# Transformer block with gated attention branches, cross attention and feed-forward network

A Trainium2 kernel in raw Bass, and a series of changes to it. Each change is traced through the code, then its result is given.

The kernel runs one transformer block over 512 tokens: two self-attention branches merged through gates, an output projection, cross attention to `mem` and a gated feed-forward network. Weights arrive as 496 tiles through the four slots of `raw`. The scalar engine copies each tile to `w_hi`, the vector engine puts the remainder in `w_lo`, and the tensor engine multiplies both, counted by `hi_done`, `lo_done` and `unit_done`. Most weight products go to the two `acc` banks, which the vector engine empties and counts with `acc_free`. SBUF regions opened in `ExitStack` scopes are reused by later tensors, so loads into them are ordered by semaphore waits.

## The inputs

The reference program's inputs, by name, type and shape:

~~~text
x: float32 [1, 512, 2048]
mem: float32 [1, 256, 2048]
positions: int32 [1, 512]
norm_mix_g: float32 [1, 2048]
w_in: float32 [1, 2048, 4608]
sinks: float32 [1, 16]
w_branch_a: float32 [1, 1024, 2048]
w_branch_b: float32 [1, 1024, 2048]
w_gate: float32 [1, 2048, 4096]
b_gate: float32 [1, 4096]
w_out: float32 [1, 2048, 2048]
norm_cross_g: float32 [1, 2048]
norm_mem_g: float32 [1, 2048]
w_xq: float32 [1, 2048, 512]
w_xkv: float32 [1, 2048, 1024]
w_xo: float32 [1, 512, 2048]
norm_ffn_g: float32 [1, 2048]
w_gu: float32 [1, 2048, 11264]
w_down: float32 [1, 5632, 2048]
final_norm_g: float32 [2048]
~~~

## The kernel

This version passes the check below. Parts that the changes do not touch are left out, as marked.

~~~python
import numpy as np
from contextlib import ExitStack, contextmanager
import concourse.bass as bass
from concourse import mybir
P = 128
D = 2048
S = 512
KT = D // P
HD = 64
HALF = HD // 2
SWA_HEADS, SWA_KV = D // 128, D // 128 // 4
SWA_W, KV_W = SWA_HEADS * HD, SWA_KV * HD
SB_W = (D // 128) * HD
PAIRS = SB_W // P
MIX_KT = SB_W // P
NM = 256
XH, XD = 4, 128
FFN = -(-8 * D // 768) * 256
UK = 8
RING = 4
AHEAD = RING - 1
GROUP = 4
GROUPS = FFN // P // GROUP
X_TILES = 2
CHUNK = 64
EPS = 1e-6
NEG = -1e30
ROPE_THETA = 10000.0
QT = S // P
U_SB = 0
U_DB = U_SB + PAIRS * 6
U_SWA = U_DB + KT * 3
U_DA = U_SWA + 4 * 2 + PAIRS * 2
U_OUT = U_DA + KT * 3
U_X = U_OUT + KT * 2
U_XO = U_X + 3 * XH * 2
U_FFN = U_XO + KT // 2
FFN_UNITS = GROUP * 4 + KT // 2
UNITS = U_FFN + GROUPS * FFN_UNITS
A_DB = PAIRS * 4
A_SWA = A_DB + KT * 2
A_DA = A_SWA + 4 + PAIRS
A_OUT = A_DA + KT * 2
A_X = A_OUT + KT * 2
A_XO = A_X + 3 * XH + 2
A_FFN = A_XO + KT
A_END = A_FFN + GROUPS * (GROUP * 2 + KT)
G_MIX, G_CROSS, G_MEM, G_FFN, G_FINAL = (KT * n for n in range(5))
B_GATE = 5 * KT
SINK = B_GATE + 2 * KT
PARAMS = SINK + SWA_HEADS // 2
DUOS = PAIRS // 2
SWA_STEPS = 2 * DUOS
SHIFTED = QT - 1
FILLERS = (4, 6, 3, 3)
ROPED = ("k0", "q0", "q1", "q2", "q3", "q4", "k1", "q5", "q6", "q7")
ROPED_FOR = tuple(max(ROPED.index(f"q{2 * d + 1}"), ROPED.index(f"k{2 * d // 4}")) + 1 for d in range(DUOS))
ROTATED = ((3, 4), (5, 6), (8, 9))
SB_OFF = (0, 512, 1024, 896)
SB_LEN = tuple(S - P * j for j in range(QT))
SB_COLS = sum(SB_LEN)
ROUND = float(3 << 22)
TWO_PI = (6.28125, 0.0019350051879882812, float(2 * np.pi - 6.28125 - 0.0019350051879882812))
PI_DOWN = 3.1415925
MERGED_EARLY = 6
class Tally:
    def __init__(self, n=0):
        self.n, self.loops = n, []
    def at(self, k=0):
        v = self.n + k
        for i, stride in self.loops:
            v = i * stride + v
        return v
    def add(self, k=1):
        self.n += k
@contextmanager
def repeat(eng, times, strides):
    with eng.Fori(0, times) as i:
        began = [(t, t.n, s) for t, s in strides]
        for t, s in strides:
            t.loops.append((i, s))
        yield i
        for t, n, s in began:
            assert t.n - n == s, (t.n - n, s)
            t.n = n + s * times
            t.loops.pop()
def block_kernel(nc, w, xT, xN, memT, params, rope_const, pos, out):
    F32, F32R, BF16, I32 = mybir.dt.float32, mybir.dt.float32r, mybir.dt.bfloat16, mybir.dt.int32
    ALU, ACT, AX = mybir.AluOpType, mybir.ActivationFunctionType, mybir.AxisListType
    ctx = ExitStack()
    with ctx:
        def sb(name, shape, dt, stack=ctx):
            return stack.enter_context(nc.sbuf_tensor(name, shape, dt))
        def sem(name):
            return ctx.enter_context(nc.semaphore(name))
# ... lines 96 to 132 left out
        with ExitStack() as a:
            cos_t = sb("cos_t", [P, S], F32, a)
            sin_t = sb("sin_t", [P, S], F32, a)
            ka = sb("ka", [P, S], F32, a)
            va = sb("va", [P, QT + SHIFTED, KV_W], F32, a)
            qa = sb("qa", [P, 8 * P], F32, a)
            pr = [sb(f"pr{n}", [P, 8, P], F32, a) for n in range(2)]
            stat_a = sb("stat_a", [P, 2, 6, 8], F32, a)
        mem_stat = sb("mem_stat", [P, NM], F32)
        qx = sb("qx", [P, XH, S], F32)
        with ExitStack() as a:
            mem = sb("mem", [P, KT, NM], F32, a)
        with ExitStack() as a:
            kx = sb("kx", [P, XH, NM], F32, a)
            vx = sb("vx", [P, 2, XH * XD], F32, a)
            s_x = sb("s_x", [P, 4, NM], F32, a)
            pt_x = sb("pt_x", [P, 2, S], F32, a)
        with ExitStack() as a:
            gt = sb("gt", [P, S], F32, a)
            sg = sb("sg", [P, S], F32, a)
        va_t = tuple(pr[0][:, 4 * n:4 * n + 4, :].rearrange("p a b -> p (a b)") for n in range(2))
        pos_t = qa[:, 0:S]
        gate_b, gate_a = (scaled, vt), (pos_t, rb)
        diag = sq_sum
        square_tmp = (gt, sg)
        acc = [ctx.enter_context(nc.psum_tensor(f"acc{n}", [P, S], F32)) for n in range(2)]
        ps = [ctx.enter_context(nc.psum_tensor(f"ps{n}", [P, 3 * S], F32)) for n in range(2)]
        raw_in = [sem(f"raw_in{n}") for n in range(RING)]
        hi_done, lo_done = sem("hi_done"), sem("lo_done")
        unit_done = sem("unit_done")
        half_done = sem("half_done")
        acc_free = sem("acc_free")
        par_in, pos_in, mem_in = sem("par_in"), sem("pos_in"), sem("mem_in")
        x_in = [sem(f"x_in{n}") for n in range(KT // X_TILES)]
        const_ready, const_r_ready = sem("const_ready"), sem("const_r_ready")
        x_tokens_in = sem("x_tokens_in")
        token_squared, diag_ready, rstd_in = sem("token_squared"), sem("diag_ready"), sem("rstd_in")
        h_hi, h_lo = sem("h_hi"), sem("h_lo")
        mg_hi, mg_lo = sem("mg_hi"), sem("mg_lo")
        mem_hi, mem_lo = sem("mem_hi"), sem("mem_lo")
        cross_squared, cross_summed = sem("cross_squared"), sem("cross_summed")
        squared, squares_added = sem("squared"), sem("squares_added")
        sq_ready, sq_done = sem("sq_ready"), sem("sq_done")
        stat_done, std_ready, rstd_ready = sem("stat_done"), sem("std_ready"), sem("rstd_ready")
        z_done, t_done, pv_done = sem("z_done"), sem("t_done"), sem("pv_done")
        zb_ready, lb_ready, p_ready = sem("zb_ready"), sem("lb_ready"), sem("p_ready")
        soft_ready = sem("soft_ready")
        p_hi_done, p_lo_done = sem("p_hi_done"), sem("p_lo_done")
        u_ready, a_ready, a_hi_done, a_lo_done = (sem(n) for n in ("u_ready", "a_ready", "a_hi_done", "a_lo_done"))
        o_hi_done = sem("o_hi_done")
        ps_free = sem("ps_free")
        qk_hi_done, qk_lo_done = sem("qk_hi_done"), sem("qk_lo_done")
        tr_done, v_hi_done, va_ready = sem("tr_done"), sem("v_hi_done"), sem("va_ready")
        sig_ready, mix_ready = sem("sig_ready"), sem("mix_ready")
        ang_ready, trig_ready = sem("ang_ready"), sem("trig_ready")
        rot_ready, qa_ready = sem("rot_ready"), sem("qa_ready")
# ... lines 189 to 194 left out
        def act_tile(k):
            return act_hi[:, k, :], act_lo[:, k, :]
        def hc_tile(k):
            return act_tile(k) if k < UK else (act2_hi[:, k - UK, :], act2_lo[:, k - UK, :])
        def o_tile(k):
            return o_hi[:, k, :], o_lo[:, k, :]
        def act2_tile(k):
            return act2_hi[:, k, :], act2_lo[:, k, :]
        mem_hi_v = act_hi[:, UK:KT, :].rearrange("p a (b n) -> p (a b) n", n=NM)
        mem_lo_v = act_lo[:, UK:KT, :].rearrange("p a (b n) -> p (a b) n", n=NM)
        def mem_tile(k):
            return mem_hi_v[:, k, :], mem_lo_v[:, k, :]
        def f(ap):
            return ap.bitcast(F32)
        def swa_rows(d, hf, n):
            rows, bank = slice(HD * n, HD * n + HD), slice(S * n, S * (n + 1))
            return (rows, slice(2 * d, 2 * d + 2), slice(2 * P * hf, 2 * P * (hf + 1))), (rows, bank)
        block = ctx.enter_context(nc.Block())
        @block.sync
        def _(sp):
            sp.dma_start(raw[:, 0, :], w[0, :, :]).then_inc(raw_in[0], 16)
            for c in range(KT // X_TILES):
                part = slice(X_TILES * c, X_TILES * (c + 1))
                sp.dma_start(x[:, part, :], xT[:, part, :]).then_inc(x_in[c], 16)
                if c == 0:
                    for s in (1, 2):
                        sp.dma_start(raw[:, s, :], w[s, :, :]).then_inc(raw_in[s], 16)
            sp.dma_start(raw[:, 3, :], w[3, :, :]).then_inc(raw_in[3], 16)
            with sp.Fori(1, UNITS // RING) as i:
                for s in range(RING):
                    sp.wait_ge(lo_done, i * RING + (s - RING + 1))
                    sp.dma_start(raw[:, s, :], w[i * RING + s, :, :]).then_inc(raw_in[s], 16)
            for m in range(KT):
                sp.wait_ge(out_ready, m + 1)
                sp.dma_start(out[m, :, :], x[:, m, :]).then_inc(stored, 16)
            sp.wait_ge(stored, 16 * KT)
        @block.gpsimd
        def _(pool):
            step = Tally()
            def link(ins):
                ins.then_inc(sq_ready, 1)
                step.add()
                pool.wait_ge(sq_ready, step.at())
            link(nc.gpsimd.memset(ident[:], 0.0))
            link(nc.gpsimd.affine_select(out=ident[:], in_=ident[:], compare_op=ALU.not_equal, fill=1.0,
                                         base=0, pattern=[[-1, P]], channel_multiplier=1))
            nc.gpsimd.memset(ones[:], 1.0).then_inc(const_ready, 1)
            nc.gpsimd.memset(eps_t[:], EPS).then_inc(const_ready, 1)
            link(nc.gpsimd.memset(zb[0][:, 0:P], 1.0))
            nc.gpsimd.affine_select(out=zb[0][:, 0:P], in_=zb[0][:, 0:P], compare_op=ALU.is_gt, fill=0.0,
                                    base=0, pattern=[[-1, P]], channel_multiplier=1).then_inc(const_ready, 1)
            link(nc.gpsimd.memset(sb_mask[:], 0.0))
            for j in range(QT):
                d = sb_mask[:, SB_OFF[j]:SB_OFF[j] + P]
                last = nc.gpsimd.affine_select(out=d, in_=d, compare_op=ALU.is_gt, fill=NEG, base=0,
                                               pattern=[[1, P]], channel_multiplier=-1)
            last.then_inc(const_ready, 1)
            def squares(tile, tmp, total):
                link(nc.gpsimd.tensor_tensor(tmp, tile, tile, ALU.mult))
                link(nc.gpsimd.tensor_tensor(total, total, tmp, ALU.add))
            pool.wait_ge(mem_in, 16)
            link(nc.gpsimd.memset(mem_stat[:], 0.0))
            with repeat(pool, KT, [(step, 2)]) as m:
                squares(mem[:, m, :], rstd[:, 0:NM], mem_stat[:])
            nc.gpsimd.tensor_copy(mem_stat[:, 0:1], mem_stat[:, 0:1]).then_inc(sq_done, 1)
            pool.wait_ge(acc_free, A_OUT + KT + 1)
            link(nc.gpsimd.memset(sq_sum[:], 0.0))
            with repeat(pool, KT, [(step, 2)]) as m:
                pool.wait_ge(acc_free, m + (A_OUT + KT + 1))
                squares(x[:, m, :], rstd[:], sq_sum[:])
            nc.gpsimd.tensor_copy(sq_sum[:, 0:1], sq_sum[:, 0:1]).then_inc(sq_done, 1)
            pool.wait_ge(acc_free, A_XO + 1)
            link(nc.gpsimd.memset(sq_sum[:], 0.0))
            for m in range(KT):
                pool.wait_ge(cross_squared, m + 1)
                nc.gpsimd.tensor_tensor(sq_sum[:], sq_sum[:], square_tmp[m % 2][:], ALU.add)\
                    .then_inc(cross_summed, 1)
                pool.wait_ge(cross_summed, m + 1)
        @block.scalar
        def _(act):
            act.dma_start(par[:], params).then_inc(par_in, 16)
            hd, step, pair, out_no, tr = Tally(), Tally(), Tally(), Tally(), Tally()
            def link(ins):
                ins.then_inc(act_step, 1)
                step.add()
                act.wait_ge(act_step, step.at())
            converted = Tally()
            def convert():
                s = converted.n % RING
                loop = [(i, st // RING) for i, st in converted.loops]
                turn = converted.n // RING + 1
                for i, st in loop:
                    turn = i * st + turn
                act.wait_ge(raw_in[s], turn * 16)
                if converted.loops or converted.n >= RING:
                    act.wait_ge(unit_done, converted.at(1 - RING))
                nc.scalar.activation(w_hi[:, s, :], raw[:, s, :], ACT.Copy).then_inc(hi_done, 1)
                converted.add()
            def units(n=1):
                for _ in range(n):
                    convert()
            def token_square(t):
                act.wait_ge(x_tokens_in, 16 * QT)
                nc.scalar.activation(x_tokens[:, t, :], x_tokens[:, t, :], ACT.Square,
                                     accum_out=token_stat[:, 0, t:t + 1]).then_inc(token_squared, 1)
            nc.scalar.preload_act_table_set("sqrt_and_others")
            convert()
            act.wait_ge(par_in, 16)
            for m in range(KT):
                if m % X_TILES == 0:
                    act.wait_ge(x_in[m // X_TILES], 16)
                nc.scalar.activation(act_hi[:, m, :], x[:, m, :], ACT.Copy,
                                     scale=par[:, G_MIX + m:G_MIX + m + 1]).then_inc(h_hi, 1)
                if m == X_TILES - 1:
                    units(2)
                if m >= KT - QT:
                    t = m - (KT - QT)
                    act.dma_start(x_tokens[:, t, :], xN[:, t, :]).then_inc(x_tokens_in, 16)
            units(2)
            for t in range(QT):
                token_square(t)
            act.wait_ge(token_squared, QT)
            act.wait_ge(const_ready, 4)
            nc.scalar.activation(token_stat[:, 1, :], token_stat[:, 0, :], ACT.Sqrt, bias=eps_t[:, 0:1],
                                 scale=1.0 / D).then_inc(std_ready, 1)
            units(2)
            def std(n, bank, dst, width):
                act.wait_ge(stat_done, n)
                nc.scalar.activation(dst[:, 0:width], bank[:, 0:width], ACT.Sqrt, bias=eps_t[:, 0:1],
                                     scale=1.0 / D).then_inc(std_ready, 1)
            def soft_exp(par_):
                act.wait_ge(zb_ready, hd.at(1 + par_))
                link(nc.scalar.activation(pf[par_][:], zb[par_][:], ACT.Abs))
                link(nc.scalar.activation(pf[par_][:], pf[par_][:], ACT.Exp, scale=-1.0))
            def soft_ln(par_):
                nc.scalar.activation(pf[par_][:], pf[par_][:], ACT.Ln, bias=1.0).then_inc(soft_ready, 1)
# ... lines 331 to 336 left out
            def p_high(par_):
                act.wait_ge(p_ready, hd.at(1 + par_))
                nc.scalar.activation(pa_hi[par_][:], pf[par_][:], ACT.Copy).then_inc(p_hi_done, 1)
            def a_high(par_):
                act.wait_ge(u_ready, hd.at(1 + par_))
                nc.scalar.activation(pf[par_][:], zb[par_][:], ACT.Exp).then_inc(a_ready, 1)
                act.wait_ge(a_ready, hd.at(1 + par_))
                nc.scalar.activation(pa_hi[par_][:], pf[par_][:], ACT.Copy).then_inc(a_hi_done, 1)
            def o_high(par_):
                act.wait_ge(pv_done, hd.at(1 + par_))
                rows = slice(HD * par_, HD * par_ + HD)
                nc.scalar.activation(o_hi[rows, pair.at(), :], ps[par_][rows, 0:S], ACT.Copy)\
                    .then_inc(o_hi_done, 1)
            def read_out():
                act.wait_ge(acc_free, out_no.at(1))
                out_no.add()
            def qk_high(dst):
                read_out()
                nc.scalar.activation(dst[:], scaled[:], ACT.Copy).then_inc(qk_hi_done, 1)
            def v_high():
                act.wait_ge(tr_done, tr.at(1))
                nc.scalar.activation(v_hi[:], acc[1][:], ACT.Copy).then_inc(v_hi_done, 1)
                tr.add()
                out_no.add()
# ... lines 361 to 389 left out
            def sigmoid(tile, column):
                read_out()
                nc.scalar.activation(tile[:], tile[:], ACT.Sigmoid, bias=par[:, bass.ds(column, 1)])\
                    .then_inc(sig_ready, 1)
            def gates(gate_tiles, first, merge=lambda first, n: None):
                def turn(m):
                    units(2)
                    out_no.add(2)
                    for b in range(2):
                        units(2)
                        sigmoid(gate_tiles[b], m + (b + 2 + first))
                nc.scalar.preload_act_table_set("sigmoid_and_others")
                with repeat(act, (KT // 2 - 1) // 2, [(converted, 12), (out_no, 8)]) as i:
                    turn(i * 4)
                    turn(i * 4 + 2)
                turn(KT - 4)
                merge(0, MERGED_EARLY)
                units()
                merge(MERGED_EARLY, KT - 2 - MERGED_EARLY)
                units()
                out_no.add(2)
                merge(KT - 2, 2)
# ... lines 412 to 427 left out
            act.wait_ge(ps_free, 2 + 2 * PAIRS)
            act.dma_start(pos_t.bitcast(I32), pos).then_inc(pos_in, 16)
            gates(gate_b, B_GATE + KT)
            act.wait_ge(ang_ready, 1)
# ... lines 432 to 434 left out
            def rotate(r):
                act.wait_ge(unit_done, U_SWA + 6 + 2 * r)
                if r:
                    act.wait_ge(qa_ready, r)
# ... lines 439 to 452 left out
            def swa_pt(d, hf):
                act.wait_ge(ptr_done, 2 * d + hf + 1)
                nc.scalar.activation(pr[hf][:], ps[hf][:, 0:2 * S].rearrange("p (b k) -> p b k", b=8), ACT.Copy)\
                    .then_inc(pt_ready, 1)
# ... lines 457 to 482 left out
                    units()
                swa_o(d, 1)
                if FILLERS[d] > 4:
                    units()
                    rotate(7)
                    units()
            for b in range(2):
                sigmoid(gate_a[b], B_GATE + b)
            swa.n, hd.n = SWA_STEPS, 2 * PAIRS + SWA_STEPS
            def merged_high(first, n):
                act.wait_ge(unit_done, U_OUT - 2)
                for m in range(first, first + n):
                    act.wait_ge(mix_ready, m + 1)
                    nc.scalar.activation(act_hi[:, m, :], merged[:, m, :], ACT.Copy).then_inc(mg_hi, 1)
            gates(gate_a, B_GATE, merged_high)
            act.wait_ge(unit_done, U_OUT)
            for c in range(KT // X_TILES):
                part = slice(X_TILES * c, X_TILES * (c + 1))
                act.dma_start(x[:, part, :], xT[:, part, :]).then_inc(x_in[c], 16)
            act.dma_start(mem[:], memT).then_inc(mem_in, 16)
            with repeat(act, KT // 4, [(converted, 4)]):
                units(4)
            out_no.add(KT)
            def x_high(dst, m, gain):
                read_out()
                nc.scalar.activation(dst, x[:, m, :], ACT.Copy, scale=par[:, bass.ds(m + gain, 1)])\
                    .then_inc(h_hi, 1)
            for half, dst in ((0, act_hi), (1, act2_hi)):
                with repeat(act, 2, [(converted, 4), (out_no, 4)]) as i:
                    for b in range(4):
                        units()
                        x_high(dst[:, i * 4 + b, :], i * 4 + (b + UK * half), G_CROSS)
            act.wait_ge(unit_done, U_X)
            act.wait_ge(mem_in, 16)
            def mem_high(first, n):
                for m in range(first, first + n):
                    nc.scalar.activation(mem_hi_v[:, m, :], mem[:, m, :], ACT.Copy,
                                         scale=par[:, G_MEM + m:G_MEM + m + 1]).then_inc(mem_hi, 1)
            mem_high(0, KT // 2)
# ... lines 522 to 541 left out
            def x_o(h):
                act.wait_ge(pv_done, hd.at(1))
                nc.scalar.activation(act2_hi[:, h, :], ps[h % 2][:, 2 * S:3 * S], ACT.Copy).then_inc(o_hi_done, 1)
                hd.add()
# ... lines 546 to 549 left out
            for h in range(1, XH - 1):
# ... lines 551 to 553 left out
                units()
            act.wait_ge(unit_done, U_XO)
            x_o(0)
            x_o(1)
# ... lines 558 to 562 left out
            for n in range(KT // 2):
                units()
                for m in (2 * n, 2 * n + 1):
# ... lines 566 to 568 left out
                    nc.scalar.activation(square_tmp[m % 2][:], x[:, m, :], ACT.Square).then_inc(cross_squared, 1)
            def hidden(t, first=False):
                if first:
                    units()
# ... lines 573 to 582 left out
            def final_square(m):
# ... lines 584 to 586 left out
                nc.scalar.activation(square_tmp[m % 2][:] if m else sq_sum[:], x[:, m, :], ACT.Square)\
                    .then_inc(squared, 1)
            def ffn(first=0, last=False):
                with repeat(act, GROUP - first, [(converted, 4), (out_no, 2)]) as t:
                    hidden(t + first)
# ... lines 592 to 609 left out
        def _(dve):
            hd, step, pair, out_no, tr, sig = Tally(), Tally(), Tally(), Tally(), Tally(), Tally()
            converted, swa, hid = Tally(), Tally(), Tally()
            def link(ins):
                ins.then_inc(dve_step, 1)
                step.add()
                dve.wait_ge(dve_step, step.at())
            def units(n=1):
                for _ in range(n):
                    s = converted.n % RING
                    dve.wait_ge(hi_done, converted.at(1))
                    nc.vector.tensor_tensor(w_lo[:, s, :], raw[:, s, :], f(w_hi[:, s, :]), ALU.subtract)\
                        .then_inc(lo_done, 1)
                    converted.add()
            def output():
                a = acc[out_no.n % 2]
                out_no.add()
                return a
            unit = Tally()
            def rstd_of(n, dst, width):
                dve.wait_ge(std_ready, n)
                nc.vector.reciprocal(dst[:, 0:width], dst[:, 0:width]).then_inc(rstd_ready, 1)
                dve.wait_ge(rstd_ready, n)
            def scale_out(dst, k=2):
                unit.add(k)
                dve.wait_ge(unit_done, unit.at())
                nc.vector.tensor_tensor(dst, output()[:], rstd[:], ALU.mult).then_inc(acc_free, 1)
            nc.vector.memset(stat_x[:, 2, :], 0.0).then_inc(hid_lo, 1)
            for n in range(2):
                nc.vector.memset(stat_x[:, n, :], 0.0).then_inc(ps_free, 1)
            dve.wait_ge(const_ready, 4)
            nc.vector.tensor_copy(ones_r[:], ones[:]).then_inc(const_r_ready, 1)
            nc.vector.tensor_copy(tri_r[:], zb[0][:, 0:P]).then_inc(const_r_ready, 1)
            units(1)
            h = Tally()
            def x_low(dst, hi, m, gain):
                dve.wait_ge(h_hi, h.at(1))
                nc.vector.scalar_tensor_tensor(dst, x[:, m, :], par[:, bass.ds(m + gain, 1)], f(hi),
                                               ALU.mult, ALU.subtract).then_inc(h_lo, 1)
                h.add()
            for m in range(KT):
                x_low(act_lo[:, m, :], act_hi[:, m, :], m, G_MIX)
                if m == X_TILES - 1:
                    units(2)
            units(2)
            dve.wait_ge(std_ready, 1)
            nc.vector.reciprocal(token_stat[:, 2, :], token_stat[:, 1, :]).then_inc(rstd_ready, 1)
            dve.wait_ge(rstd_ready, 1)
            for t in range(QT):
                last = nc.vector.tensor_scalar(diag[:, P * t:P * (t + 1)], ident[:], token_stat[:, 2, t:t + 1], None,
                                               ALU.mult)
            last.then_inc(diag_ready, 1)
            units(2)
            def z_out(n):
                dve.wait_ge(z_done, hd.at(1 + n))
                nc.vector.scalar_tensor_tensor(zb[n][:], ps[n][:, 0:SB_COLS], HD ** -0.5, sb_mask[:],
                                               ALU.mult, ALU.add).then_inc(zb_ready, 1)
            def softplus(n):
                dve.wait_ge(soft_ready, hd.at(1 + n))
                nc.vector.scalar_tensor_tensor(pf[n][:], zb[n][:], 0.0, pf[n][:], ALU.max, ALU.add)\
                    .then_inc(p_ready, 1)
            def log_beta(n):
                dve.wait_ge(p_ready, hd.at(1 + n))
                nc.vector.tensor_tensor(zb[n][:], zb[n][:], pf[n][:], ALU.subtract).then_inc(lb_ready, 1)
            def p_low(n):
                dve.wait_ge(p_hi_done, hd.at(1 + n))
                nc.vector.tensor_tensor(pa_lo[n][:], pf[n][:], f(pa_hi[n][:]), ALU.subtract)\
                    .then_inc(p_lo_done, 1)
            def tail(n):
                dve.wait_ge(t_done, hd.at(1 + n))
                nc.vector.tensor_tensor(zb[n][:], zb[n][:], ps[n][:, 0:SB_COLS], ALU.subtract)\
                    .then_inc(u_ready, 1)
            def a_low(n):
                dve.wait_ge(a_hi_done, hd.at(1 + n))
                nc.vector.tensor_tensor(pa_lo[n][:], pf[n][:], f(pa_hi[n][:]), ALU.subtract)\
                    .then_inc(a_lo_done, 1)
            def o_low(n):
                dve.wait_ge(o_hi_done, hd.at(1 + n))
                rows = slice(HD * n, HD * n + HD)
                nc.vector.tensor_tensor(o_lo[rows, pair.at(), :], ps[n][rows, 0:S], f(o_hi[rows, pair.at(), :]),
                                        ALU.subtract).then_inc(ps_free, 1)
            qk = Tally()
            def qk_scale():
                dve.wait_ge(qk_lo_done, qk.at())
                scale_out(scaled[:])
            def qk_low(hi, lo):
                dve.wait_ge(qk_hi_done, qk.at(1))
                nc.vector.tensor_tensor(lo[:], scaled[:], f(hi[:]), ALU.subtract).then_inc(qk_lo_done, 1)
                qk.add()
            def qk_out(hi, lo):
                qk_scale()
                qk_low(hi, lo)
# ... lines 702 to 747 left out
            unit.add(4)
            dve.wait_ge(unit_done, unit.at())
            nc.vector.tensor_tensor(scaled[:], ps[1][:, 0:S], rstd[:], ALU.mult).then_inc(acc_free, 1)
            out_no.add()
# ... lines 752 to 764 left out
            def gates(gate_tiles, first_pass):
                def branches(m, last=False):
                    for b in range(2):
                        if last and b:
                            merged_low(MERGED_EARLY, KT - 2 - MERGED_EARLY)
                        g = gate_tiles[b][:]
                        units()
                        unit.add()
                        dve.wait_ge(unit_done, unit.at())
                        dve.wait_ge(sig_ready, sig.at(1))
                        sig.add()
                        dst = merged[:, m + b, :]
                        nc.vector.tensor_tensor(dst if first_pass else g, output()[:], g, ALU.mult)\
                            .then_inc(acc_free, 1)
                        if not first_pass:
                            dve.wait_ge(acc_free, out_no.at())
                            nc.vector.tensor_tensor(dst, dst, g, ALU.add).then_inc(mix_ready, 1)
                            mixed.add()
                def next_gates():
                    for b in range(2):
                        units(2)
                        if not first_pass and b == 0:
                            dve.wait_ge(mix_ready, mixed.at())
                        scale_out(gate_tiles[b][:])
                moves = [(converted, 12), (unit, 12), (out_no, 8), (sig, 4)]
                with repeat(dve, (KT // 2 - 1) // 2, moves + ([] if first_pass else [(mixed, 4)])) as i:
                    for n in range(2):
                        branches(i * 4 + 2 * n)
                        next_gates()
                branches(KT - 4)
                next_gates()
                if not first_pass:
                    merged_low(0, MERGED_EARLY)
                branches(KT - 2, not first_pass)
                if not first_pass:
                    merged_low(KT - 2, 2)
            def merged_low(first, n):
                for m in range(first, first + n):
                    dve.wait_ge(mg_hi, m + 1)
# ... lines 804 to 819 left out
            def rope(r):
                unit.add(2)
                dve.wait_ge(unit_done, unit.at())
                if r:
                    dve.wait_ge(qa_ready, r)
                dve.wait_ge(rot_ready, r + 1)
                def chunks(t):
                    return t[:].rearrange("p (c q) -> p c q", q=CHUNK)
# ... lines 828 to 835 left out
            def v_out(n, width, dst):
                dve.wait_ge(tr_done, tr.at(1))
                nc.vector.tensor_copy(dst, output()[:].rearrange("p (a b) -> p a b", b=width)).then_inc(acc_free, 1)
                tr.add()
# ... lines 840 to 923 left out
            def add_out(m):
                nc.vector.tensor_tensor(x[:, m, :], x[:, m, :], output()[:], ALU.add).then_inc(acc_free, 1)
            for m in range(KT):
                if m % X_TILES == 0:
                    dve.wait_ge(x_in[m // X_TILES], 32)
                units()
                unit.add()
                dve.wait_ge(unit_done, unit.at())
                add_out(m)
            for half, hi, lo in ((0, act_hi, act_lo), (1, act2_hi, act2_lo)):
                with repeat(dve, 2, [(converted, 4), (unit, 4), (out_no, 4), (h, 4)]) as i:
                    for b in range(4):
                        units()
                        unit.add()
                        dve.wait_ge(unit_done, unit.at())
                        add_out(i * 4 + (b + UK * half))
                        x_low(lo[:, i * 4 + b, :], hi[:, i * 4 + b, :], i * 4 + (b + UK * half), G_CROSS)
            def mem_low(first, n):
                for m in range(first, first + n):
                    dve.wait_ge(mem_hi, m + 1)
# ... lines 944 to 952 left out
            def kv_out(dst):
                unit.add(2)
                dve.wait_ge(unit_done, unit.at())
                nc.vector.tensor_tensor(dst, output()[:, 0:NM], mem_stat[:], ALU.mult).then_inc(acc_free, 1)
            rstd_of(3, mem_stat, NM)
# ... lines 958 to 1008 left out
            for m in range(KT):
                if m % 2 == 0:
                    units()
                dve.wait_ge(half_done if m % 2 == 0 else unit_done, unit.at(1 - (0 if m % 2 else U_XO)))
                add_out(m)
                if m:
# ... lines 1015 to 1018 left out
            half = Tally(KT // 2)
            def hidden(t, first=False):
                if first:
                    units()
# ... lines 1023 to 1033 left out
                unit.add(2)
                dve.wait_ge(unit_done, unit.at())
                nc.vector.tensor_tensor(gt[:], gt[:], output()[:], ALU.mult).then_inc(acc_free, 1)
                dve.wait_ge(hid_hi, hid.at(1))
# ... lines 1038 to 1040 left out
            def add_final_square(m):
                if 1 <= m < KT - 1:
# ... lines 1043 to 1045 left out
                    nc.vector.tensor_tensor(sq_sum[:], sq_sum[:], square_tmp[m % 2][:], ALU.add)\
                        .then_inc(squares_added, 1)
            def ffn(first=0, last=False):
                with repeat(dve, GROUP - first, [(converted, 4), (unit, 4), (out_no, 2), (sig, 1), (step, 2),
                                                 (hid, 1)]) as t:
                    hidden(t + first)
                def down(m, split):
# ... lines 1053 to 1056 left out
                    if last:
                        add_final_square(m - 1)
                    dve.wait_ge(unit_done, unit.at(1))
                    add_out(m + 1)
                    if last:
# ... lines 1062 to 1083 left out
        def _(pe):
            u, out_no, hd, tr, swa = Tally(), Tally(), Tally(), Tally(), Tally()
            half, hid = Tally(), Tally()
            def output():
# ... lines 1088 to 1091 left out
                return a
            def unit(dst, tiles, start, stop, arrive=None):
                s = u.n % RING
                pe.wait_ge(lo_done, u.at(1))
                for k, (ah, al) in enumerate(tiles):
                    if arrive:
# ... lines 1098 to 1101 left out
                    last = nc.tensor.matmul(dst, wl, ah, start=False, stop=stop and k == UK - 1)
                last.then_inc(unit_done, 1)
                u.add()
            def two_outputs(ready=None, value=None):
                s = u.n % RING
                pe.wait_ge(lo_done, u.at(1))
                order = [(n, k) for n in range(2) for k in range(GROUP)]
                if ready:
# ... lines 1110 to 1113 left out
                for n, k in order:
# ... lines 1115 to 1123 left out
                    if k == GROUP - 1:
                        last.then_inc(unit_done if n else half_done, 1)
                u.add()
            def panel(tile, width=S, arrive=None):
                dst = output()[:, 0:width]
                for n in range(2):
                    unit(dst, [tile(UK * n + k) for k in range(UK)], n == 0, n == 1,
                         arrive and (lambda k, n=n: arrive(UK * n + k)))
            def stat(n, ready, value, bank, src, width):
                pe.wait_ge(ready, value)
                nc.tensor.matmul(bank[:, 0:width], ones[:], src[:, 0:width], start=True, stop=True)\
                    .then_inc(stat_done, 1)
# ... lines 1136 to 1208 left out
            for ks in (range(X_TILES), *(range(k, k + 1) for k in range(X_TILES, UK))):
                for n in range(3):
                    pe.wait_ge(lo_done, n + 1)
                    for k in ks:
                        pe.wait_ge(h_lo, k + 1)
# ... lines 1214 to 1217 left out
                    if ks[-1] == UK - 1:
                        last.then_inc(unit_done, 1)
            u.add(3)
            out_no.add(3)
# ... lines 1222 to 1231 left out
            def gates(o_written, late):
                def branches():
                    for b in range(2):
                        unit(output()[:], [o_tile(k) for k in range(UK)], True, True,
                             (lambda k: (ps_free, 2 + o_written - (0 if k >= UK - late else 2))) if b == 0 else None)
                def next_gates():
                    panel(act_tile)
                    panel(act_tile)
                with repeat(pe, (KT // 2 - 1) // 2, [(u, 12), (out_no, 8)]):
                    for _ in range(2):
                        branches()
                        next_gates()
                branches()
                next_gates()
                branches()
            gates(2 * PAIRS, 1)
            assert out_no.n == A_SWA and u.n == U_SWA
            def swa_scores(d, hf):
                if hf == 0:
# ... lines 1251 to 1253 left out
                for b in range(4):
                    c = 4 * hf + b
                    keys = slice(CHUNK * max(c - 1, 0), CHUNK * max(c - 1, 0) + P)
                    for n in range(2):
                        rows = slice(HD * n, HD * n + HD)
                        last = nc.tensor.matmul(ps[hf][:, S * n + P * b:S * n + P * (b + 1)],
                                                qa[rows, P * c:P * (c + 1)],
                                                ka[rows, keys], start=True, stop=True)
                last.then_inc(s_done, 1)
            def swa_turn(d, hf):
                pe.wait_ge(prob_ready, 2 * d + hf + 1)
                for b in range(8):
                    last = nc.tensor.transpose(ps[hf][:, P * b:P * (b + 1)], pr[hf][:, b, :], ident[:])
                last.then_inc(ptr_done, 1)
            def swa_values(d, hf):
                pe.wait_ge(pt_ready, 2 * d + hf + 1)
                for b in range(4):
                    c = 4 * hf + b
                    block = c // 2 if c % 2 or c == 0 else QT + c // 2 - 1
                    for n in range(2):
                        at = S * n + P * b
                        kv = P * (2 * d // GQ) + HD * n
                        last = nc.tensor.matmul(ps[hf][HD * n:HD * n + HD, at:at + P], va[:, block, kv:kv + HD],
                                                pr[hf][:, 4 * n + b, :], start=True, stop=True)
                last.then_inc(pv_done, 1)
            panel(act_tile)
            panel(act_tile)
            panel(act_tile)
            pe.wait_ge(ps_free, 2 + 2 * PAIRS)
            pe.wait_ge(acc_free, A_SWA + 2)
            starts = [P * b for b in range(QT)] + [P * b + CHUNK for b in range(SHIFTED)]
            for n in range(2):
                for b, at in enumerate(starts):
                    last = nc.tensor.transpose(ps[n][:, P * b:P * (b + 1)], va_t[n][:, at:at + P], ident[:])
# ... lines 1288 to 1293 left out
            def filler():
                if fill.n % 2 == 0:
                    fill_dst.append(output()[:])
                unit(fill_dst[-1], second if fill.n % 2 else first, fill.n % 2 == 0, fill.n % 2 == 1)
                fill.add()
            fill_dst = []
# ... lines 1300 to 1316 left out
            def out_units(n, turns):
                with repeat(pe, turns, [(u, 4), (out_no, 4)]):
                    for b in range(4):
                        unit(output()[:], [act_tile(UK * n + k) for k in range(UK)], True, True)
# ... lines 1321 to 1390 left out
            def ffn_first():
                panel(act_tile, arrive=lambda k: (h_lo, 2 * KT + k + 1))
                stat(4, cross_summed, KT, ps[0], sq_sum, S)
                panel(act_tile)
# ... lines 1395 to 1421 left out
def columns(m, n):
    return m[:, P * n:P * (n + 1)]
GQ = SWA_HEADS // SWA_KV
LOWER = [g * GQ + i for g in range(0, SWA_KV, 2) for i in range(GQ)]
HEADS = [h + o * GQ for h in LOWER for o in (0, 1)]
# ... lines 1427 to 1432 left out
def weight_stream(w_in, w_gate, w_a, w_b, w_out, w_xq, w_xkv, w_xo, w_gu, w_down):
# ... lines 1434 to 1444 left out
    for g in range(GROUPS):
        for t in range(GROUP):
            parts += [stream(columns(w_gu, g * GROUP + t)), stream(columns(w_gu, FFN // P + g * GROUP + t))]
        parts += [stream(w_down[width * g:width * (g + 1)])]
    return np.concatenate(parts)
def tiles(v):
    return v.reshape(-1, P).T
def kernel(x, mem, positions, norm_mix_g, w_in, sinks, w_branch_a, w_branch_b, w_gate, b_gate, w_out,
           norm_cross_g, norm_mem_g, w_xq, w_xkv, w_xo, norm_ffn_g, w_gu, w_down, final_norm_g):
    import concourse.bacc as bacc
    from concourse.bass_utils import run_bass_kernel_spmd
    a = {k: np.asarray(v) for k, v in locals().items() if k not in ("bacc", "run_bass_kernel_spmd")}
    w = weight_stream(*(a[k][0] for k in ("w_in", "w_gate", "w_branch_a", "w_branch_b", "w_out", "w_xq", "w_xkv",
                                          "w_xo", "w_gu", "w_down")))
    sinks = a["sinks"][0][HEADS].reshape(DUOS, 2, 2).transpose(1, 0, 2).reshape(2, SWA_HEADS // 2)
    params = np.concatenate(
        [tiles(a[k].reshape(-1)) for k in ("norm_mix_g", "norm_cross_g", "norm_mem_g", "norm_ffn_g", "final_norm_g",
                                           "b_gate")]
        + [np.repeat(sinks, HD, axis=0)], axis=1)
    inv = (ROPE_THETA ** (-np.arange(HALF, dtype=np.float64) / HALF)).astype(np.float32)
    sign = np.repeat(np.array([-1, 1], np.float32), HALF)
    arrays = {
        "w_stream": w,
        "x_t": a["x"][0].T.reshape(KT, P, S).transpose(1, 0, 2),
        "x_n": a["x"][0].reshape(QT, P, D).transpose(1, 0, 2),
        "mem_t": a["mem"][0].T.reshape(KT, P, NM).transpose(1, 0, 2),
        "params": params,
        "rope_const": np.stack([np.tile(inv, P // HALF), np.tile(sign, P // HD)], axis=1),
        "pos": np.broadcast_to(a["positions"].astype(np.int32), (P, S)),
    }
    arrays = {k: np.ascontiguousarray(v) for k, v in arrays.items()}
    nc = bacc.Bacc("TRN2", target_bir_lowering=False, num_devices=1)
    args = [nc.dram_tensor(k, v.shape, mybir.dt.from_np(v.dtype), kind="ExternalInput").ap() for k, v in arrays.items()]
    out = nc.dram_tensor("out_t", (KT, P, S), mybir.dt.float32, kind="ExternalOutput").ap()
    block_kernel(nc, *args, out)
    r = run_bass_kernel_spmd(nc, [arrays], core_ids=[0])
    return r.results[0]["out_t"].reshape(D, S).T[None]
~~~

## The check

Each version is built for the chip and then run in the instruction-level simulator with its race detector on. The run must end, and the outputs must be finite and agree with the reference within bounds. A version can fail by a data race (a PSUM bank conflict among them), a semaphore race, a deadlock, NaN or inf, wrong values, a read of memory that it has not written, or a refusal by the build. The simulator fills memory that was never written with NaN and refuses most reads of bytes that still belong to an earlier tile.

## Change 1, to the kernel above

~~~diff
--- before.py
+++ after.py
@@ -220,10 +220,18 @@
                     for s in (1, 2):
                         sp.dma_start(raw[:, s, :], w[s, :, :]).then_inc(raw_in[s], 16)
             sp.dma_start(raw[:, 3, :], w[3, :, :]).then_inc(raw_in[3], 16)
-            with sp.Fori(1, UNITS // RING) as i:
-                for s in range(RING):
-                    sp.wait_ge(lo_done, i * RING + (s - RING + 1))
-                    sp.dma_start(raw[:, s, :], w[i * RING + s, :, :]).then_inc(raw_in[s], 16)
+            def ring(first, end):
+                with sp.Fori(first, end) as i:
+                    for s in range(RING):
+                        sp.wait_ge(lo_done, i * RING + (s - RING + 1))
+                        sp.dma_start(raw[:, s, :], w[i * RING + s, :, :]).then_inc(raw_in[s], 16)
+            ring(1, U_OUT // RING + 1)
+            sp.wait_ge(unit_done, U_OUT)
+            for c in range(KT // X_TILES):
+                part = slice(X_TILES * c, X_TILES * (c + 1))
+                sp.dma_start(x[:, part, :], xT[:, part, :]).then_inc(x_in[c], 16)
+            sp.dma_start(mem[:], memT).then_inc(mem_in, 16)
+            ring(U_OUT // RING + 1, UNITS // RING)
             for m in range(KT):
                 sp.wait_ge(out_ready, m + 1)
                 sp.dma_start(out[m, :, :], x[:, m, :]).then_inc(stored, 16)
@@ -495,11 +503,6 @@
                     act.wait_ge(mix_ready, m + 1)
                     nc.scalar.activation(act_hi[:, m, :], merged[:, m, :], ACT.Copy).then_inc(mg_hi, 1)
             gates(gate_a, B_GATE, merged_high)
-            act.wait_ge(unit_done, U_OUT)
-            for c in range(KT // X_TILES):
-                part = slice(X_TILES * c, X_TILES * (c + 1))
-                act.dma_start(x[:, part, :], xT[:, part, :]).then_inc(x_in[c], 16)
-            act.dma_start(mem[:], memT).then_inc(mem_in, 16)
             with repeat(act, KT // 4, [(converted, 4)]):
                 units(4)
             out_no.add(KT)
~~~

The reload of `x` and the load of `mem` move from the scalar queue to the sync queue, between two parts of the weight loop and behind a wait for `unit_done` at `U_OUT`. Two things are to be checked: whether `unit_done` at `U_OUT` implies that the vector engine's gate reads of `pos_t`, in bytes `mem` takes over, have ended, and whether `ring(1, U_OUT // RING + 1)` loads every weight tile that wait needs.

`U_OUT` is 168, so the last turn of `gates(gate_a, B_GATE, merged_high)` uses units 166 and 167. For `m` = 14, `b` = 0 the gate tile `g` is `pos_t`, which is `qa[:, 0:S]`. The vector engine waits for `unit_done` at 167, multiplies output 106 into `g`, waits for `acc_free`, and then reads `g` again in `nc.vector.tensor_tensor(dst, dst, g, ALU.add).then_inc(mix_ready, 1)`. Unit 167 goes into the other `acc` bank and uses neither result. The weight splits run ahead of the products (at least seven stand before the first `scale_out`, and a gate pass splits as many tiles as it uses), so `lo_done` does not tie unit 167 to that add. `unit_done` can reach 168 with the add still to come.

`ring(1, U_OUT // RING + 1)` runs `i` = 1 to 42 and loads tiles 4 to 171, which covers tile 167. Its last wait is `lo_done` at 168. The sync queue therefore gets through and issues `sp.dma_start(mem[:], memT)` behind `unit_done` alone. That write into the bytes of `qa` is unordered against the vector engine's add that reads `pos_t`: a data race.

Verdict: it fails with a data race.

Result: the version failed with a data race.

~~~text
RaceCondition: Single-core race (core 0)
WRITE(mem) without proper synchronization with prior op READ(qa) which is DVE instruction #597, but this WRITE is only synchronized with DVE instructions through #588. The current op is SDMA packets on HWDGE queue of SP (qSPDynamicHW) engines 0,1,2,3,4,5,6,7,8,9,10,11,12,13,14,15 (#188 on engine 0).
Prior Instruction I-3278 : DVE TensorTensor wait:S[acc_free]>=107 out=[dt.float32@merged_set+7168:[[8192, 128], [1, 512]]] in=[dt.float32@merged_set+7168:[[8192, 128], [1, 512]], dt.float32@qa_set:[[1024, 128], [1, 512]]] op=AluOpType.add  update:S[mix_ready]++1
[cut]
~~~

## Change 2, to the kernel above

This one passes the check and is taken as given; some later changes start from it.

~~~diff
--- before.py
+++ after.py
@@ -220,10 +220,19 @@
                     for s in (1, 2):
                         sp.dma_start(raw[:, s, :], w[s, :, :]).then_inc(raw_in[s], 16)
             sp.dma_start(raw[:, 3, :], w[3, :, :]).then_inc(raw_in[3], 16)
-            with sp.Fori(1, UNITS // RING) as i:
-                for s in range(RING):
-                    sp.wait_ge(lo_done, i * RING + (s - RING + 1))
-                    sp.dma_start(raw[:, s, :], w[i * RING + s, :, :]).then_inc(raw_in[s], 16)
+            def ring(first, end):
+                with sp.Fori(first, end) as i:
+                    for s in range(RING):
+                        sp.wait_ge(lo_done, i * RING + (s - RING + 1))
+                        sp.dma_start(raw[:, s, :], w[i * RING + s, :, :]).then_inc(raw_in[s], 16)
+            ring(1, U_OUT // RING + 1)
+            sp.wait_ge(unit_done, U_OUT)
+            for c in range(KT // X_TILES):
+                part = slice(X_TILES * c, X_TILES * (c + 1))
+                sp.dma_start(x[:, part, :], xT[:, part, :]).then_inc(x_in[c], 16)
+            sp.wait_ge(mix_ready, KT)
+            sp.dma_start(mem[:], memT).then_inc(mem_in, 16)
+            ring(U_OUT // RING + 1, UNITS // RING)
             for m in range(KT):
                 sp.wait_ge(out_ready, m + 1)
                 sp.dma_start(out[m, :, :], x[:, m, :]).then_inc(stored, 16)
@@ -495,11 +504,6 @@
                     act.wait_ge(mix_ready, m + 1)
                     nc.scalar.activation(act_hi[:, m, :], merged[:, m, :], ACT.Copy).then_inc(mg_hi, 1)
             gates(gate_a, B_GATE, merged_high)
-            act.wait_ge(unit_done, U_OUT)
-            for c in range(KT // X_TILES):
-                part = slice(X_TILES * c, X_TILES * (c + 1))
-                act.dma_start(x[:, part, :], xT[:, part, :]).then_inc(x_in[c], 16)
-            act.dma_start(mem[:], memT).then_inc(mem_in, 16)
             with repeat(act, KT // 4, [(converted, 4)]):
                 units(4)
             out_no.add(KT)
~~~

## Change 3, to the kernel above

~~~diff
--- before.py
+++ after.py
@@ -165,7 +165,7 @@
         par_in, pos_in, mem_in = sem("par_in"), sem("pos_in"), sem("mem_in")
         x_in = [sem(f"x_in{n}") for n in range(KT // X_TILES)]
         const_ready, const_r_ready = sem("const_ready"), sem("const_r_ready")
-        x_tokens_in = sem("x_tokens_in")
+        x_tokens_in = [sem(f"x_tokens_in{t}") for t in range(QT)]
         token_squared, diag_ready, rstd_in = sem("token_squared"), sem("diag_ready"), sem("rstd_in")
         h_hi, h_lo = sem("h_hi"), sem("h_lo")
         mg_hi, mg_lo = sem("mg_hi"), sem("mg_lo")
@@ -212,15 +212,34 @@
         block = ctx.enter_context(nc.Block())
         @block.sync
         def _(sp):
-            sp.dma_start(raw[:, 0, :], w[0, :, :]).then_inc(raw_in[0], 16)
-            for c in range(KT // X_TILES):
+            def weights(n):
+                if n >= RING:
+                    sp.wait_ge(lo_done, n - RING + 1)
+                sp.dma_start(raw[:, n % RING, :], w[n, :, :]).then_inc(raw_in[n % RING], 16)
+            def features(c):
                 part = slice(X_TILES * c, X_TILES * (c + 1))
                 sp.dma_start(x[:, part, :], xT[:, part, :]).then_inc(x_in[c], 16)
-                if c == 0:
-                    for s in (1, 2):
-                        sp.dma_start(raw[:, s, :], w[s, :, :]).then_inc(raw_in[s], 16)
-            sp.dma_start(raw[:, 3, :], w[3, :, :]).then_inc(raw_in[3], 16)
-            with sp.Fori(1, UNITS // RING) as i:
+            def tokens(t):
+                sp.dma_start(x_tokens[:, t, :], xN[:, t, :]).then_inc(x_tokens_in[t], 16)
+            weights(0)
+            features(0)
+            weights(1)
+            weights(2)
+            for c in range(1, 4):
+                features(c)
+            tokens(0)
+            tokens(1)
+            weights(3)
+            features(4)
+            features(5)
+            tokens(2)
+            features(6)
+            features(7)
+            weights(4)
+            tokens(3)
+            for n in range(RING + 1, 2 * RING):
+                weights(n)
+            with sp.Fori(2, UNITS // RING) as i:
                 for s in range(RING):
                     sp.wait_ge(lo_done, i * RING + (s - RING + 1))
                     sp.dma_start(raw[:, s, :], w[i * RING + s, :, :]).then_inc(raw_in[s], 16)
@@ -294,7 +313,7 @@
                 for _ in range(n):
                     convert()
             def token_square(t):
-                act.wait_ge(x_tokens_in, 16 * QT)
+                act.wait_ge(x_tokens_in[t], 16)
                 nc.scalar.activation(x_tokens[:, t, :], x_tokens[:, t, :], ACT.Square,
                                      accum_out=token_stat[:, 0, t:t + 1]).then_inc(token_squared, 1)
             nc.scalar.preload_act_table_set("sqrt_and_others")
@@ -307,12 +326,14 @@
                                      scale=par[:, G_MIX + m:G_MIX + m + 1]).then_inc(h_hi, 1)
                 if m == X_TILES - 1:
                     units(2)
-                if m >= KT - QT:
-                    t = m - (KT - QT)
-                    act.dma_start(x_tokens[:, t, :], xN[:, t, :]).then_inc(x_tokens_in, 16)
-            units(2)
-            for t in range(QT):
-                token_square(t)
+                if m == UK - 1:
+                    token_square(0)
+                    token_square(1)
+                    units()
+                if m == UK + 3:
+                    token_square(2)
+            units()
+            token_square(3)
             act.wait_ge(token_squared, QT)
             act.wait_ge(const_ready, 4)
             nc.scalar.activation(token_stat[:, 1, :], token_stat[:, 0, :], ACT.Sqrt, bias=eps_t[:, 0:1],
@@ -651,7 +672,9 @@
                 x_low(act_lo[:, m, :], act_hi[:, m, :], m, G_MIX)
                 if m == X_TILES - 1:
                     units(2)
-            units(2)
+                if m == UK - 1:
+                    units()
+            units()
             dve.wait_ge(std_ready, 1)
             nc.vector.reciprocal(token_stat[:, 2, :], token_stat[:, 1, :]).then_inc(rstd_ready, 1)
             dve.wait_ge(rstd_ready, 1)
~~~

The `x_tokens` loads move to the sync queue with one semaphore per tile, and the early weight loads, `token_square` calls and `units` calls are reordered. Two things are to be checked: whether the bytes of `x_tokens` are free of other use when the earlier loads are issued, and whether the sync queue's `lo_done` waits can all be met by loads and conversions that do not depend on later sync loads.

In the kernel above, the scalar queue issued the `x_tokens` loads from `m` = 12 on, behind waits for `raw_in`, `par_in` and `x_in` only. Those order nothing on the pool, vector or tensor engine, so that placement already needed bytes free of their early work. What it did follow is the scalar engine's own copies and the sync loads: `act_hi`, `w_hi`, `par`, `raw` and `x`. All of these are still to be read at `m` = 12, so none can share bytes with `x_tokens`. Each tile now adds 16 to its own `x_tokens_in[t]`, and `token_square(t)` waits for that 16.

`weights(4)` to `weights(7)` wait for `lo_done` at 1 to 4. Splits 1 to 3 need tiles 0 to 2 and `x` slice 0. Split 4, at `m` = 7 on both engines, needs slices 0 to 3, `tokens(0)`, `tokens(1)` and tile 3. All of these are issued before `weights(4)`. Tile 8 waits for 5: tile 4, slices 4 to 7 and `tokens(2)`, issued earlier, plus `unit_done` at 1, which unit 0 gives from eight `h_lo` and, as units 0 to 2 are interleaved, tiles 0 to 2. Both engines convert 1, 2, 1, 1 and 2 tiles, so counts and order match.

Verdict: it passes the check.

Result: the version passed the check.

## Change 4, to the kernel above

~~~diff
--- before.py
+++ after.py
@@ -1269,7 +1269,7 @@
                 pe.wait_ge(pt_ready, 2 * d + hf + 1)
                 for b in range(4):
                     c = 4 * hf + b
-                    block = c // 2 if c % 2 or c == 0 else QT + c // 2 - 1
+                    block = QT + c // 2 if c % 2 and c < 2 * QT - 1 else c // 2
                     for n in range(2):
                         at = S * n + P * b
                         kv = P * (2 * d // GQ) + HD * n
@@ -1465,12 +1465,12 @@
     sign = np.repeat(np.array([-1, 1], np.float32), HALF)
     arrays = {
         "w_stream": w,
-        "x_t": a["x"][0].T.reshape(KT, P, S).transpose(1, 0, 2),
-        "x_n": a["x"][0].reshape(QT, P, D).transpose(1, 0, 2),
+        "x_t": a["x"][0][::-1].T.reshape(KT, P, S).transpose(1, 0, 2),
+        "x_n": a["x"][0][::-1].reshape(QT, P, D).transpose(1, 0, 2),
         "mem_t": a["mem"][0].T.reshape(KT, P, NM).transpose(1, 0, 2),
         "params": params,
         "rope_const": np.stack([np.tile(inv, P // HALF), np.tile(sign, P // HD)], axis=1),
-        "pos": np.broadcast_to(a["positions"].astype(np.int32), (P, S)),
+        "pos": np.broadcast_to(a["positions"].astype(np.int32)[:, ::-1], (P, S)),
     }
     arrays = {k: np.ascontiguousarray(v) for k, v in arrays.items()}
     nc = bacc.Bacc("TRN2", target_bir_lowering=False, num_devices=1)
@@ -1478,4 +1478,4 @@
     out = nc.dram_tensor("out_t", (KT, P, S), mybir.dt.float32, kind="ExternalOutput").ap()
     block_kernel(nc, *args, out)
     r = run_bass_kernel_spmd(nc, [arrays], core_ids=[0])
-    return r.results[0]["out_t"].reshape(D, S).T[None]
+    return r.results[0]["out_t"].reshape(D, S).T[None, ::-1]
~~~

The host reverses the token order of `x_t`, `x_n`, `pos` and the output, and `swa_values` picks its `va` block by a new formula. Two things are to be checked: whether the `va` block covers the same tokens as the `keys` slice of `ka` in `swa_scores`, and whether `sb_mask` and the `SB_LEN` layout let each query see the right keys in reversed order.

`swa_scores` takes `keys` from `CHUNK * max(c - 1, 0)`, so chunk `c` above 0 scores the 128 tokens of chunks `c - 1` and `c`. The list `starts` puts `va` blocks 0 to 3 at 0, 128, 256, 384 and blocks 4 to 6 at 64, 192, 320. The new formula gives blocks 0, 4, 1, 5, 2, 6, 3, 3 for `c` = 0 to 7, which begin at 0, 64, 128, 192, 256, 320, 384, 384. The keys begin at 0, 0, 64, 128, 192, 256, 320, 384. For `c` = 1 to 6 every probability multiplies the value of a token 64 places from its key.

`sb_mask` keeps a diagonal entry where column minus partition is above 0, and `SB_LEN` gives block `j` the columns from 128`j` to the end. Keys lie on partitions, because the product that fills `ps[par_][rows, 0:S]` contracts over them. A query thus sees keys of lower index. The diff leaves that rule as it is, but reversal makes a lower index a later token, so this branch attends to the future. Both branches feed `merged`, and the output has wrong values.

Verdict: it gives wrong values.

Result: the version gave wrong values.

~~~text
output 0 (1, 512, 2048): relative error 1.396e+00 (under 2e-2 is asked for); farthest at (0, 121, 1665): -10.452150344848633 for 9.850130081176758
~~~

## Change 5, on top of change 2

~~~diff
--- before.py
+++ after.py
@@ -230,7 +230,6 @@
             for c in range(KT // X_TILES):
                 part = slice(X_TILES * c, X_TILES * (c + 1))
                 sp.dma_start(x[:, part, :], xT[:, part, :]).then_inc(x_in[c], 16)
-            sp.wait_ge(mix_ready, KT)
             sp.dma_start(mem[:], memT).then_inc(mem_in, 16)
             ring(U_OUT // RING + 1, UNITS // RING)
             for m in range(KT):
@@ -504,6 +503,11 @@
                     act.wait_ge(mix_ready, m + 1)
                     nc.scalar.activation(act_hi[:, m, :], merged[:, m, :], ACT.Copy).then_inc(mg_hi, 1)
             gates(gate_a, B_GATE, merged_high)
+            act.wait_ge(unit_done, U_OUT)
+            for c in range(KT // X_TILES):
+                part = slice(X_TILES * c, X_TILES * (c + 1))
+                act.dma_start(x[:, part, :], xT[:, part, :]).then_inc(x_in[c], 16)
+            act.dma_start(mem[:], memT).then_inc(mem_in, 16)
             with repeat(act, KT // 4, [(converted, 4)]):
                 units(4)
             out_no.add(KT)
~~~

The sync queue's `mix_ready` wait before the `mem` load is removed, and the scalar queue also issues the `x` reload and `mem` load after `gates`. Two things are to be checked: whether `unit_done` at `U_OUT` implies that the earlier uses of the bytes `mem` takes over have ended, and whether `x_in` at 32 means that no reload of that `x` slice is outstanding when `add_out` updates it.

The sync queue's `mem` load now stands behind `sp.wait_ge(unit_done, U_OUT)` alone, a wait for 168. That count comes from the tensor engine's unit 167. The vector engine's work on unit 166, with `m` = 14 and `b` = 0, multiplies output 106 into `g`, which is `pos_t` in `qa`, waits for `acc_free`, and then reads `g` in `nc.vector.tensor_tensor(dst, dst, g, ALU.add).then_inc(mix_ready, 1)`. Unit 167 fills the other `acc` bank, and its weights were split ahead, so it needs none of this. `unit_done` at 168 leaves that add open, and the load writes the bytes of `qa` that it reads.

Each `x_in[c]` now receives 16 from the first load and 16 from each of two reloads, so 32 leaves 16 owed when `add_out` updates `x`. This second fault comes later. The scalar queue issues its copies only after `merged_high(KT - 2, 2)`, which waits for `mix_ready` at 16, after the add in question. The sync queue's `mem` write needs no such add, so the data race on `mem` against `qa` is met first.

Verdict: it fails with a data race.

Result: the version failed with a data race.

~~~text
RaceCondition: Single-core race (core 0)
WRITE(mem) without proper synchronization with prior op READ(qa) which is DVE instruction #597, but this WRITE is only synchronized with DVE instructions through #588. The current op is SDMA packets on HWDGE queue of SP (qSPDynamicHW) engines 0,1,2,3,4,5,6,7,8,9,10,11,12,13,14,15 (#188 on engine 0).
Prior Instruction I-3288 : DVE TensorTensor wait:S[acc_free]>=107 out=[dt.float32@merged_set+7168:[[8192, 128], [1, 512]]] in=[dt.float32@merged_set+7168:[[8192, 128], [1, 512]], dt.float32@qa_set:[[1024, 128], [1, 512]]] op=AluOpType.add  update:S[mix_ready]++1
[cut]
~~~

## Change 6, on top of change 2

~~~diff
--- before.py
+++ after.py
@@ -227,12 +227,15 @@
                         sp.dma_start(raw[:, s, :], w[i * RING + s, :, :]).then_inc(raw_in[s], 16)
             ring(1, U_OUT // RING + 1)
             sp.wait_ge(unit_done, U_OUT)
-            for c in range(KT // X_TILES):
-                part = slice(X_TILES * c, X_TILES * (c + 1))
-                sp.dma_start(x[:, part, :], xT[:, part, :]).then_inc(x_in[c], 16)
+            for n in range(U_OUT + RING, U_OUT + 2 * RING):
+                for c in range(2 * (n % RING), 2 * (n % RING) + 2):
+                    part = slice(X_TILES * c, X_TILES * (c + 1))
+                    sp.dma_start(x[:, part, :], xT[:, part, :]).then_inc(x_in[c], 16)
+                sp.wait_ge(lo_done, n - RING + 1)
+                sp.dma_start(raw[:, n % RING, :], w[n, :, :]).then_inc(raw_in[n % RING], 16)
             sp.wait_ge(mix_ready, KT)
             sp.dma_start(mem[:], memT).then_inc(mem_in, 16)
-            ring(U_OUT // RING + 1, UNITS // RING)
+            ring(U_OUT // RING + 2, UNITS // RING)
             for m in range(KT):
                 sp.wait_ge(out_ready, m + 1)
                 sp.dma_start(out[m, :, :], x[:, m, :]).then_inc(stored, 16)
~~~

The `x` reload on the sync queue is interleaved, two slices at a time, with four weight loads taken from the start of the second `ring`. Two things are to be checked: whether each `lo_done` wait among them can be met with only the `x` slices issued before it, and whether every weight tile is still loaded once, in order, into its `raw` slot.

The loop runs `n` = 172 to 175 and issues `x` slices 0 and 1, 2 and 3, 4 and 5, 6 and 7 ahead of waits for `lo_done` at 169, 170, 171 and 172. Those counts need the splits of tiles 168 to 171, which `ring(1, U_OUT // RING + 1)` has already loaded. Even if the vector engine made all four splits inside its `for m in range(KT):` loop, one per `m`, they would fall at `m` = 0 to 3. That loop waits for `x_in[0]` at `m` = 0 and `x_in[1]` at `m` = 2, and both slices are issued before the first of the waits. The units it would wait for between them, 168 to 170, use tiles 168 to 170. Besides its load, `convert()` of tile 171 asks for `unit_done` at 168, which the queue has already waited for.

The first ring ends at tile 171. The four loads put 172 to 175 into slots `n % RING` = 0 to 3, and `lo_done` at `n - RING + 1` says that the slot's former tile has been split. `ring(U_OUT // RING + 2, UNITS // RING)` starts at `i` = 44, tile 176, and ends at 495. Each `raw_in` keeps its order, and the `mem` load keeps its `mix_ready` wait at 16.

Verdict: it passes the check.

Result: the version passed the check.
